# A change to a kernel

A Trainium2 kernel in raw Bass. Each change is traced through the code before it is run; then its result is given, and at the end why.

## The inputs

From the reference program:

~~~python
D_MODEL = 1024
BATCH = 1
SEQ = 1024
DEPTH = 1
DEC_BATCH = 8
DEC_SEQ = 4
PAST_LEN = 4096
PAGE_SIZE = 128
N_HEADS = 8
QK_NOPE = 64
QK_ROPE = 32
V_DIM = 64
Q_LORA = 384
KV_LORA = 256
CONV_DIM = 512
CONV_WIDTH = 31
D_FF = 2816
N_MEM = 256
MEM_HEADS = 4
MEM_HEAD_DIM = D_MODEL // MEM_HEADS
ROPE_BASE = 10000.0
EPS = 1e-6
QUERY_BLOCK = 128
NEG_INF = -1e30
ATTN_SCALE = (QK_NOPE + QK_ROPE) ** -0.5
MEM_SCALE = MEM_HEAD_DIM ** -0.5
D_IN = Q_LORA + KV_LORA + QK_ROPE + 2 * CONV_DIM
D_MIX = N_HEADS * V_DIM + CONV_DIM
kernel_name = 'hymba_mla_conformer_macaron_decoder_step'
~~~

The reference program's inputs, by name, type and shape:

~~~text
x_prompt: float32 [1, 1024, 1024]
x_sample: float32 [8, 4, 1024]
mem_prompt: float32 [1, 256, 1024]
cache_kv_latent: float32 [1, 320, 128, 256]
cache_k_rope: float32 [1, 320, 128, 32]
state_conv: float32 [1, 8, 30, 512]
cache_mem_k: float32 [1, 8, 256, 4, 256]
cache_mem_v: float32 [1, 8, 256, 4, 256]
page_table: int32 [8, 32]
ffn1_norm: float32 [1, 1024]
ffn1_w_gate: float32 [1, 1024, 2816]
ffn1_w_up: float32 [1, 1024, 2816]
ffn1_w_down: float32 [1, 2816, 1024]
mix_norm: float32 [1, 1024]
w_in: float32 [1, 1024, 1696]
q_norm: float32 [1, 384]
w_q_up: float32 [1, 384, 768]
kv_norm: float32 [1, 256]
w_k_up: float32 [1, 256, 8, 64]
w_v_up: float32 [1, 256, 8, 64]
conv_w: float32 [1, 31, 512]
conv_b: float32 [1, 512]
conv_ln_g: float32 [1, 512]
conv_ln_b: float32 [1, 512]
w_out: float32 [1, 1024, 1024]
cross_norm: float32 [1, 1024]
mem_norm: float32 [1, 1024]
w_cq: float32 [1, 1024, 1024]
w_mk: float32 [1, 1024, 1024]
w_mv: float32 [1, 1024, 1024]
w_co: float32 [1, 1024, 1024]
ffn2_norm: float32 [1, 1024]
ffn2_w_gate: float32 [1, 1024, 2816]
ffn2_w_up: float32 [1, 1024, 2816]
ffn2_w_down: float32 [1, 2816, 1024]
final_norm: float32 [1024]
~~~

## The kernel

This version passes the check below. Parts that the changes do not touch are left out, as marked.

~~~python
from contextlib import ExitStack
import numpy as np
import concourse.bass as bass
from concourse import mybir
F32 = mybir.dt.float32
F32R = mybir.dt.float32r
I32 = mybir.dt.int32
ALU = mybir.AluOpType
ACT = mybir.ActivationFunctionType
AX_X = mybir.AxisListType.X
P = 128
D_MODEL = 1024
SEQ = 1024
DEC_BATCH = 8
DEC_SEQ = 4
PAST_LEN = 4096
PAGE = 128
N_HEADS = 8
QK_NOPE = 64
QK_ROPE = 32
QK = QK_NOPE + QK_ROPE
V_DIM = 64
Q_LORA = 384
KV_LORA = 256
CONV_DIM = 512
CONV_WIDTH = 31
# ... lines 27 to 35 left out
NS = DEC_BATCH * DEC_SEQ
T = SEQ + NS
NTT = 3
TT = T // NTT
KC = D_MODEL // P
QT = SEQ // P
PAST = CONV_WIDTH - 1
# ... lines 43 to 52 left out
US = PAST + SEQ + DEC_BATCH * (PAST + DEC_SEQ)
U_S0 = PAST + SEQ
# ... lines 55 to 66 left out
G_LNG = 57
G_LNB = 61
N_G = 65
C_IDENT = 0
C_ONES = 128
C_CMASK = 256
C_ROT = 384
C_SEL = C_ROT + P
# ... lines 75 to 79 left out
C_SIN = C_COS + T
# ... lines 81 to 87 left out
    half = QK_ROPE // 2
# ... lines 89 to 108 left out
class Steps:
    def __init__(self, eng, sem):
        self.eng, self.sem, self.base, self.n, self.stack = eng, sem, 0, 0, []
    def mark(self, ins):
        ins.then_inc(self.sem, 1)
        self.n += 1
# ... lines 115 to 123 left out
def hybrid_layer(nc, a, o):
    ctx = ExitStack()
    with ctx:
        base0 = -(-nc.sbuf_base // 32) * 32
        limit = nc.sbuf_usable_end
        def at(name, shape, off, dt=F32):
            size = 4
            for s in shape[1:]:
                size *= s
            assert off + size <= limit, (name, off, size, limit)
            return nc.alloc_sbuf_tensor_at(name, shape, dt, offset=off)
        cur = [base0]
        def put(name, shape, dt=F32):
            off = cur[0]
# ... lines 138 to 142 left out
        x_off = cur[0]
# ... lines 144 to 152 left out
        gains = put("gains", [P, N_G])
        conv_w = put("conv_w", [P, 4, CONV_WIDTH])
        epsc = put("epsc", [P, 1])
# ... lines 156 to 159 left out
        c_s = put("c_s", [P, 2, NS])
        c_snat = put("c_snat", [P, KV_LORA])
        kr_s = put("kr_s", [P, NS])
        rest = cur[0]
        ident = const[:, C_IDENT:C_IDENT + P]
        ones = const[:, C_ONES:C_ONES + P]
        h_hi = at("h_hi", [P, KC, T], rest, F32R)
        h_lo = at("h_lo", [P, KC, T], rest + 4 * KC * T, F32R)
        h_end = rest + 8 * KC * T
        GMAX = max(FF_GROUPS)
        g_hi = at("g_hi", [P, GMAX, T], h_end, F32R)
        g_lo = at("g_lo", [P, GMAX, T], h_end + 4 * GMAX * T, F32R)
        tmp_ffn = h_end + 8 * GMAX * T
        x_in = at("x_in", [P, 2, D_MODEL], h_end)
# ... lines 174 to 183 stand in the diff
        nt_ffn = late_tiles("_ffn", tmp_ffn, tmp_ffn + 24 * TT, tmp_ffn + 36 * TT, tmp_ffn + 48 * TT)
        silu_t = at("silu_t", [P, NTT, TT], tmp_ffn)
        gated = at("gated", [P, NTT, TT], tmp_ffn + 12 * TT)
        z = at("z", [P, 6, T], h_end)
        z_end = h_end + 4 * 6 * T
        o_off = (limit - 4 * 9 * 512) // 32 * 32
# ... lines 190 to 202 stand in the diff
        st_in = at("st_in", [120, 2, CONV_DIM], x_off + 4 * 9 * (KV_LORA + QK_ROPE) + 4096)
# ... lines 204 to 220 stand in the diff
        SLOT = 4 * ROW_KEYS * KV_LORA
        kr_off = rest + SLOT
        c_off = [rest] + [kr_off + 8 * ROW_KEYS * QK_ROPE + n * SLOT for n in range(SLOTS - 1)]
        c_nat = [at("c_nat%d" % n, [P, ROW_KEYS, KV_LORA], off) for n, off in enumerate(c_off)]
        kr_nat = at("kr_nat", [P, 2, ROW_KEYS * QK_ROPE], kr_off)
# ... lines 226 to 274 left out
        ps = ctx.enter_context(nc.psum_tensor("ps", [P, 8, 512], F32))
# ... lines 276 to 289 left out
        def product(pe, out, slot, c0, m, hi, lo, start, stop, first_of_unit=False):
# ... lines 291 to 295 left out
        gains_in_d, pages_in, aux_landed, rows_done = (
            sem(n) for n in ("gains_landed_and_ring", "pages_in_and_ring", "aux_landed", "rows_done"))
# ... lines 298 to 307 left out
            sem(n) for n in ("u_sig", "u_mul", "st_dve", "krot_mm_and_st_pe", "kr_done", "kvt_pe_krs_mm_and_cst_pe", "kvt_act",
                             "cst_act", "ns_done", "k_mm", "k_act", "v_mm", "v_dve"))
        st_pe, krs_mm, cs_mmx = (krot_mm, NTT), (kvt_pe, QT + 1), (kvt_pe, QT + 2)
# ... lines 311 to 313 left out
        x_moved, ropes_in, wq_split = sem("x_kept_and_back"), sem("ropes_in_and_ring"), sem("wq_split")
# ... lines 315 to 338 left out
        steps = Steps(nc.vector, chain)
# ... lines 340 to 362 left out
        sin = const[0:QK_ROPE, C_SIN:C_SIN + T]
        rot4 = const[:, C_ROT:C_ROT + P]
        rot = const[QK_NOPE:QK, C_ROT + QK_NOPE:C_ROT + QK]
        sel = const[QK_NOPE:QK, C_SEL:C_SEL + QK_ROPE]
        sel4 = const[QK_NOPE:QK, C_SEL:C_SEL + P]
        fold = const[:, C_FOLD:C_FOLD + P]
        ident_r = const[QK_NOPE:QK, C_IDENT + QK_NOPE:C_IDENT + QK]
        un_done = sem("un_done")
        uy_f = uy[:, :, :].rearrange("p a b -> p (a b)")
# ... lines 372 to 397 left out
        xo_hi, xo_lo = ([x[:, 0:4, SEQ:T].rearrange("p (h c) n -> p c h n", c=2) for x in pair]
                        for pair in ((h_hi, hx_hi), (h_lo, hx_lo)))
        norm_ends = [0, 0, 0]
# ... lines 401 to 471 stand in the diff
                    dve.wait_ge(self.s_rt, self.ot + tt + 1)
# ... lines 473 to 491 stand in the diff
                                                         Norm.s_hi, Norm.s_lo)
            def __init__(self, g0, nt, hi, lo, early=True, split=True):
                self.g0, self.nt, self.rs, self.hi, self.lo, self.early = g0, nt, nt["rs"], hi, lo, early
                self.of, self.ot = norm_ends[:2]
                norm_ends[0] += KC * NTT
                norm_ends[1] += NTT
                if split:
                    self.splits_follow()
# ... lines 500 to 502 left out
            def split_done(self, tt, k=KC - 1):
                return self.s_lo, self.oh + (NTT * k + tt + 1 if self.early else KC * tt + k + 1)
# ... lines 505 to 545 left out
            def sum(self, pe, tt):
                pe.wait_ge(self.s_acc, self.of + NTT * (KC - 1) + tt + 1 if self.of else KC * (tt + 1))
                if tt >= 2:
                    pe.wait_ge(self.s_rt, self.ot + tt - 1)
                pe.matmul(ps[:, 6 + tt % 2, 0:TT], ones, self.nt["acc"][:, tt, :], start=True, stop=True).then_inc(self.s_ms, KC)
# ... lines 551 to 553 left out
            def root(self, act, tt):
                act.wait_ge(self.s_ms, self.of + KC * (tt + 1))
                if tt >= 2:
                    act.wait_ge(self.s_rs, self.ot + tt - 1)
                act.activation(self.nt["rt"][:, tt % 2, :], ps[:, 6 + tt % 2, 0:TT], ACT.Sqrt, bias=epsc[:, 0:1],
                               scale=1.0 / D_MODEL).then_inc(self.s_rt, 1)
# ... lines 560 to 565 left out
            def low(self, dve, tt, k):
                dve.wait_ge(self.s_hi, self.oh + (NTT * k + tt + 1 if self.early else KC * tt + k + 1))
                dve.scalar_tensor_tensor(
                    out=self.lo(k, tt * TT, TT), in0=x_res[:, k, tt * TT:(tt + 1) * TT],
                    scalar=gains[:, self.g0 + k:self.g0 + k + 1], in1=self.hi(k, tt * TT, TT).bitcast(F32),
                    op0=ALU.mult, op1=ALU.subtract).then_inc(self.s_lo, 1)
# ... lines 572 to 596 left out
            def __init__(self, nth, u0, norm, nxt, wg, wu, wd):
                self.u0, self.wg, self.wu, self.wd = u0, wg, wu, wd
                self.oc, self.od, self.nth = nth * self.CHUNKS, nth * self.DOWNS, nth
                self.norm, self.nxt = norm, nxt
# ... lines 601 to 667 left out
            def act(self, act):
                self.norm.roots(act)
                for r in range(FF_ROUNDS):
                    for gi, (c0, n) in enumerate(FF_SIZES):
                        with act.Fori(0, n) as c:
                            chunk = r * FF_SPAN + c0 + c
                            for tt in range(NTT):
                                act.wait_ge(self.gate_scaled, self.oc + NTT * chunk + tt + NTT + 1)
                                act.activation(silu_t[:, tt, :], silu_t[:, tt, :], ACT.Silu).then_inc(self.silu_done, 1)
                            for tt in range(NTT):
                                act.wait_ge(self.mul_done, self.oc + NTT * chunk + tt + NTT + 1)
                                act.activation(g_hi[:, bass.ds(c, 1), tt * TT:(tt + 1) * TT], gated[:, tt:tt + 1, :],
                                               ACT.Copy).then_inc(self.ghi_done, 1)
                for k in range(KC):
                    value = 2 * NTT + self.od + self.DOWNS - NTT * KC + NTT * k
                    if self.nth == 0:
                        self.nxt.taken_up(act, k, self.x_ready, value)
                        continue
                    for tt in range(NTT):
                        act.wait_ge(self.x_ready, value + tt + 1)
                        self.nxt.square(act, k, tt)
                    for tt in range(NTT):
                        x = x_res[:, k, tt * TT:(tt + 1) * TT]
                        act.wait_ge(self.nxt.s_sq, self.nxt.of + NTT * k + tt + 1)
                        act.activation(x, x, ACT.Copy, scale=gains[:, G_FINAL + k:G_FINAL + k + 1]).then_inc(y_gained[0], 1)
# ... lines 693 to 761 left out
        class OutProjection:
            mm_done, taken = sem("linear_mm"), sem("linear_taken")
            BLOCKS = 2 * KC
            def __init__(self, nth, name, u0, nxt, hi, lo):
                self.nxt, self.u0, self.o, self.hi, self.lo = nxt, u0, nth * NTT * self.BLOCKS, hi, lo
                self.w = a[name][0].rearrange("(k p) f -> p k f", p=P)
# ... lines 768 to 809 left out
            def act(self, act):
                for mb in range(KC):
                    self.nxt.taken_up(act, mb, self.taken, self.o + 2 * NTT + NTT * KC + NTT * mb)
# ... lines 813 to 822 left out
        ffn1_n = LateNorm(G_FFN1, nt_ffn, h_high, h_low, early=False)
        mix_n = LateNorm(G_MIX, nt_ffn, h_high, h_low)
# ... lines 825 to 835 stand in the diff
        fin_n = LateNorm(G_FINAL, nt_ffn, None, None, split=False)
        w_co = OutProjection(1, "w_co", U_CO, ffn2_n, hc_high, hc_low)
        ffn2 = FFN(1, U_FFN2, ffn2_n, fin_n, a["ffn2_w_gate"][0], a["ffn2_w_up"][0], a["ffn2_w_down"][0])
        TOK = [(t * P, P) for t in range(QT)] + [(SEQ, NS)]
# ... lines 840 to 842 left out
        def _(sp):
            sp.dma_start(const[:, :], a["const"]).then_inc(const_in, 16)
            for i, (c0, w) in enumerate(TOK):
                if i >= 2:
                    sp.wait_ge(xt_done, 2 * (i - 1))
                src = a["x_prompt"][0, c0:c0 + w, :] if i < QT else a["x_sample"].rearrange("b t d -> (b t) d")
# ... lines 849 to 866 left out
            for m, cols in enumerate([0, P, 2 * P, 3 * P, 4 * P, KR0]):
                sp.wait_ge(w_split, U_WIN + m - 1)
                sp.dma_start(dst[m % 2], wr[:, :, cols:cols + P]).then_inc(w_landed[m % 2], 16)
                if m == 1:
                    sp.wait_ge(*ffn1.done())
                    sp.dma_start(x_keep, x_res[:, :, :].rearrange("p k t -> p (k t)")).then_inc(x_moved, 16)
            with sp.Fori(0, 4) as j:
# ... lines 874 to 896 stand in the diff
            sp.wait_ge(cs_stored, 16 * CS_DMAS)
            sp.wait_ge(ropes_in, 16 * N_HEADS)
            for r in range(2):
                sp.wait_ge(rope_done, NTT * (r + 1))
                for n in range(4):
                    sp.dma_start(q_all[QK_NOPE:QK, 4 * r + n, :], qr_raw[n * QK_ROPE:(n + 1) * QK_ROPE, r, :]).then_inc(ropes_in, 16)
            sp.wait_ge(v_mm, QT)
            sp.dma_start(wk_raw, a["w_k_up"][0].rearrange("(k p) h d -> p k (h d)", p=P)).then_inc(aux_landed, 16)
            sp.wait_ge(ql_mm, 3)
            sp.dma_start(mem_in[:, :, :], a["mem_prompt"][0].rearrange("(t p) d -> p t d", p=P)).then_inc(aux_landed, 16)
# ... lines 907 to 937 left out
            def ring_load(g):
                b, c = g // 4, g % 4
                src = a["cache_mem_k" if c < 2 else "cache_mem_v"][0, b].rearrange("(t p) h d -> t p (h d)", p=P)[c % 2]
# ... lines 941 to 968 left out
        def _(pool):
# ... lines 970 to 977 left out
            def low_part(m, s, w=1024):
                pool.wait_ge(w_hi_done, 2 * m + s + 1)
                pool.tensor_tensor(w_lo[:, s, 0:w], w_raw[:, s, 0:w], w_hi[:, s, 0:w].bitcast(F32),
                                   ALU.subtract).then_inc(w_split, 1)
            pool.wait_ge(const_in, 16)
            split(0, 0, True)
            split(0, 1, True)
# ... lines 985 to 993 stand in the diff
                pool.wait_ge(wq_landed[k % 2], WQ_LANDED[k % 2] + 16 * (k // 2 + 1))
                raw = raw.rearrange("p (h c) -> p h c", c=QK)
                parts = [(raw[:, :, c0:c1], *(x[:, k, N_HEADS * c0:N_HEADS * c1].rearrange("p (h c) -> p h c", h=N_HEADS)
                                             for x in (wq_hi, wq_lo))) for c0, c1 in ((0, QK_NOPE), (QK_NOPE, QK))]
                for src, hi, _ in parts:
                    pool.tensor_copy(hi, src).then_inc(wq_split, 1)
                for n, (src, hi, lo) in enumerate(parts):
                    pool.wait_ge(wq_split, 4 * k + n + 1)
                    pool.tensor_tensor(lo, src, hi.bitcast(F32), ALU.subtract).then_inc(wq_split, 1)
# ... lines 1003 to 1028 left out
        def _(pe):
# ... lines 1030 to 1048 left out
            def in_unit(m, s):
                pe.wait_ge(w_split, U_WIN + 2 * m + s + 1)
                for tt in range(NTT):
                    pe.wait_ge(z_dve, NTT * (2 * m + s) + tt + 1)
                    for k in range(KC):
                        mm = mix_n.product(pe, ps[:, NTT * s + tt, 0:TT], s, k, tt)
                    mm.then_inc(z_mm, 1)
            for s in range(2):
                in_unit(0, s)
                mix_n.sums_after(pe, s)
            with pe.Fori(1, 3) as m:
# ... lines 1060 to 1066 stand in the diff
                        if s == 0:
                            pe.wait_ge(z_dve, 8 * NTT - 4 + 4 * j + (1, 2, 4)[tt])
                        else:
                            pe.wait_ge(gate_rs, NTT * j + tt + 1)
                        for k in range(KC):
# ... lines 1072 to 1111 stand in the diff
                for k in range(2):
                    mm = product(pe, ps[:, i % 4, :], 0, k * 512 + (i // 2) * P, P,
# ... lines 1114 to 1121 stand in the diff
                for k in range(2):
                    hi, lo = (x[:, k, t * P:(t + 1) * P] for x in (ckv_hi, ckv_lo))
                    w = [x[:, 1, k * 512:(k + 1) * 512] for x in (w_hi, w_lo)]
                    mm = pe.matmul(ps[:, 4 + t % 2, :], hi, w[0], start=(k == 0), stop=False)
# ... lines 1126 to 1130 left out
            pe.wait_ge(*q_n.split_all())
            pe.wait_ge(k_act, 2 * N_HEADS)
            pe.wait_ge(v_dve, QT)
            pe.wait_ge(cs_act, 2)
            pe.wait_ge(wq_split, 12)
            def q_group(i):
                rope, n, tt = QG[i]
# ... lines 1138 to 1144 stand in the diff
                    pe.matmul(out, w[0], hi, start=(k == 0), stop=False)
                    pe.matmul(out, w[0], lo, start=False, stop=False)
                    mm = pe.matmul(out, w[1], hi, start=False, stop=(k == 2))
# ... lines 1148 to 1181 left out
            def values(i):
                t, hs = SETS[i]
                half, first, _ = half_of(i)
# ... lines 1185 to 1545 left out
        def _(act):
            for i, (c0, w) in enumerate(TOK):
                act.wait_ge(xt_done, 2 * i + 1)
                act.activation(x_res[:, 0:4, c0:c0 + w],
                               ps[:, 2 * (i % 2), :].rearrange("p (k n) -> p k n", k=4)[:, :, 0:w],
                               ACT.Copy).then_inc(xt_act, 1)
# ... lines 1552 to 1558 left out
                for k in range(KC):
                    ffn1_n.high(act, tt, k)
# ... lines 1561 to 1588 stand in the diff
                          a["state_conv"][0, :, DEC_SEQ:PAST, :].rearrange("b w c -> b (w c)")).then_inc(cs_stored, 16)
# ... lines 1590 to 1603 stand in the diff
                if rope:
                    act.activation(qr_raw[:, n, cols], ps[:, i % 6, 0:TT], ACT.Copy, scale=ATTN_SCALE).then_inc(q_ev, 1)
                    continue
                if n == 0 and tt == 0:
                    act.wait_ge(kv_stored, 16 * 4)
                    act.wait_ge(cs_stored, 16 * CS_DMAS)
                    act.wait_ge(st_dve, 8)
                    act.wait_ge(ropes_in, 16 * N_HEADS)
# ... lines 1612 to 1614 left out
            def exps(i):
# ... lines 1616 to 1619 left out
                for g in range(len(SETS[i][1])):
                    act.activation(p_t[:, i % 3, g * n:(g + 1) * n], set_scores(i)[:, g, :], ACT.Exp,
                                   bias=neg_max(i)[:, g:g + 1], scale=1.0).then_inc(exp_done, 1)
# ... lines 1623 to 1644 left out
            def d_exp(b, d):
# ... lines 1646 to 1649 left out
                if d < 2:
                    rows, out, src = P, p_soft[:, d * 512:(d + 1) * 512], ps[:, 4 + d, :]
                else:
                    rows, out, src = NS, p_soft[0:NS, 1024:1024 + NS], s_new[:, b, :]
# ... lines 1654 to 1820 left out
        def _(dve):
# ... lines 1822 to 1843 left out
            rs = mix_n.rs
            steps.mark(dve.memset(uy[:, 1:5, 0:PAST], 0.0))
            def z_scaled(m, s, tt):
                dve.wait_ge(z_mm, 2 * NTT * m + NTT * s + tt + 1)
                dve.tensor_tensor(z[:, bass.ds(2 * m + s, 1), tt * TT:(tt + 1) * TT], ps[:, NTT * s + tt:NTT * s + tt + 1, 0:TT],
                                  rs[:, tt:tt + 1, :], ALU.mult).then_inc(z_dve, 1)
# ... lines 1850 to 1854 left out
                    z_scaled(0, s, tt)
            with dve.Fori(1, 3) as m:
# ... lines 1857 to 1875 stand in the diff
                    dve.tensor_tensor(sig_t[:, tt, :], ps[:, NTT + tt, 0:TT], rs[:, tt, :], ALU.mult).then_inc(gate_rs, 1)
# ... lines 1877 to 1912 stand in the diff
            dve.tensor_scalar(rows[:, :], pages[:, :], float(ROWS), const[:, C_ROW:C_ROW + 1], ALU.mult,
                              ALU.add).then_inc(rows_done, 1)
# ... lines 1915 to 2226 left out
def kernel(**inputs):
# ... lines 2228 to 2236 left out
    a["const"] = nc.dram_tensor("in_const", (P, N_C), F32, kind="ExternalInput").ap()
# ... lines 2238 to 2241 left out
~~~

## The check

Each version is built for the chip and then run in the instruction-level simulator with its race detector on. The run must end, and the outputs must be finite and agree with the reference within bounds. A version can fail by a data race, a semaphore race, a deadlock, NaN or inf, wrong values, a read of memory that it has not written, or a refusal by the build. The simulator fills memory that was never written with NaN and refuses most reads of bytes that still belong to an earlier tile.

## Change 1, to the kernel above

~~~diff
--- before.py
+++ after.py
@@ -174,10 +174,6 @@
         vrows = at("vrows", [N_G, P], h_end + 8192)
         cwrows = at("cwrows", [CONV_WIDTH, CONV_DIM], h_end + 8192 + 512)
         y_out = at("y_out", [P, QT + 1, D_MODEL], rest)
-        def norm_tiles(tag, off):
-            sz = 4 * TT
-            return dict(sq=at("sq" + tag, [P, 4, TT], off), xn=at("xn" + tag, [P, 4, TT], off + 4 * sz),
-                        rt=at("rt" + tag, [P, 2, TT], off + 8 * sz), rs=at("rs" + tag, [P, 2, TT], off + 10 * sz))
         def late_tiles(tag, squares, factors, sums, roots):
             return dict(sq=at("sq" + tag, [P, NTT, TT], squares), rs=at("rs" + tag, [P, NTT, TT], factors),
                         acc=at("acc" + tag, [P, NTT, TT], sums), rt=at("rt" + tag, [P, 2, TT], roots))
@@ -190,13 +186,16 @@
         uy_off = o_off - 4 * 5 * US
         uy_off = uy_off // 32 * 32
         o_nat = at("o_nat", [P, QT + 1, N_HEADS * V_DIM], o_off)
-        nt_mix = norm_tiles("_mix", o_off)
+        nt_mix = dict(sq=at("sq_mix", [P, 3, TT], uy_off), rt=at("rt_mix", [P, 2, TT], o_off + 32 * TT), rs=at("rs_mix", [P, 2, TT], o_off + 40 * TT))
         uy = at("uy", [P, 5, US], uy_off)
         assert z_end <= uy_off, (z_end, uy_off)
+        XS = x_off + 4 * 9 * (KV_LORA + QK_ROPE) + 8704 + 4 * T
         cq_hi = at("cq_hi", [P, 3, T], rest, F32R)
-        cq_lo = at("cq_lo", [P, 3, T], rest + 12 * T, F32R)
-        ckv_hi = at("ckv_hi", [P, 2, T], rest + 24 * T, F32R)
-        ckv_lo = at("ckv_lo", [P, 2, T], rest + 32 * T, F32R)
+        cq_lo0 = at("cq_lo0", [P, T], rest + 12 * T, F32R)
+        cq_lo12 = at("cq_lo12", [P, 2, T], h_end + 4 * T, F32R)
+        ckv_hi = at("ckv_hi", [P, 2, T], XS, F32R)
+        ckv_lo = at("ckv_lo", [P, 2, T], h_end + 12 * T, F32R)
+        assert XS + 8 * T <= x_off + 4 * KC * T
         kv_stage = at("kv_stage", [P, QT + 1, KV_LORA], x_off)
         kr_stage = at("kr_stage", [P, QT + 1, QK_ROPE], x_off + 4 * 9 * KV_LORA)
         u_stage = at("u_stage", [NS, 2, CONV_DIM], x_off + 4 * 9 * (KV_LORA + QK_ROPE))
@@ -204,17 +203,19 @@
         u_new = at("u_new", [P, 4, NS], x_off + 4 * 9 * (KV_LORA + QK_ROPE) + 8192)
         kr_f = at("kr_f", [P, T], x_off + 4 * 9 * (KV_LORA + QK_ROPE) + 8704)
         q_all = at("q_all", [QK, N_HEADS, T], x_off)
-        v_all = at("v_all", [P, QT, N_HEADS, V_DIM + 1], rest + 40 * T)
-        v_end = rest + 40 * T + 4 * QT * N_HEADS * (V_DIM + 1)
+        v_all = at("v_all", [P, QT, N_HEADS, V_DIM + 1], rest + 20480)
+        v_end = rest + 20480 + 4 * QT * N_HEADS * (V_DIM + 1)
         k_all = at("k_all", [QK, N_HEADS, SEQ], v_end)
         assert v_end + 4 * N_HEADS * SEQ <= uy_off, (v_end, uy_off)
         wq_hi = at("wq_hi", [P, 3, N_HEADS * QK], o_off, F32R)
         wq_lo = at("wq_lo", [P, 3, N_HEADS * QK], o_off + 12 * N_HEADS * QK, F32R)
-        qr_raw = at("qr_raw", [P, 2, T], rest + 24 * T)
-        qr_rot = at("qr_rot", [P, 2, TT], rest + 32 * T)
-        p_t = at("p_t", [P, 3, SEQ], rest + 20480)
-        pt_t = at("pt_t", [P, 2, SEQ], rest + 32768)
-        assert 32768 + 8 * SEQ <= 40 * T
+        k_end = v_end + 4 * N_HEADS * SEQ
+        assert 16 * T <= 20480 and k_end <= h_end + 4 * T
+        qr_raw = at("qr_raw", [P, 2, T], h_end + 12 * T)
+        qr_rot = at("qr_rot", [P, 2, TT], h_end + 20 * T)
+        p_t = at("p_t", [P, 3, SEQ], -(-k_end // 32) * 32)
+        pt_t = at("pt_t", [P, 2, SEQ], -(-k_end // 32) * 32 + 12 * SEQ)
+        assert -(-k_end // 32) * 32 + 20 * SEQ <= uy_off and h_end + 20 * T + 8 * TT <= uy_off
         sig_t = at("sig_t", [P, NTT, TT], o_off)
         rope_t = at("rope_t", [P, TT], o_off + 12 * 4 * TT)
         assert 13 * 4 * TT <= 4 * 9 * 512
@@ -401,71 +402,57 @@
         class Norm:
             s_sq, s_ms, s_rt, s_rs, s_xn, s_hi, s_lo = (
                 sem("norm_" + s) for s in ("squares", "sums", "roots", "recips", "scaled", "hi", "lo"))
-            def __init__(self, n, width, g0, tiles, nt, src, hi=None, lo=None, inplace=None, ready=(), pool_low=False):
-                self.pool_low = pool_low
+            def __init__(self, n, width, g0, tiles, nt, src, hi, lo, by_plane):
                 self.n, self.width, self.g0, self.tiles, self.nt = n, width, g0, tiles, nt
-                self.src, self.hi, self.lo, self.inplace, self.ready = src, hi, lo, inplace, ready
+                self.src, self.hi, self.lo = src, hi, lo
                 self.of, self.ot, self.oh = norm_ends
                 norm_ends[0] += n * len(tiles)
                 norm_ends[1] += len(tiles)
-                norm_ends[2] += n * len(tiles) if hi else 0
-            def split_done(self, tt):
-                return self.s_lo, self.oh + (tt + 1) * self.n
+                norm_ends[2] += n * len(tiles)
+                self.split_order = ([(tt, k) for k in range(n) for tt in range(NTT)] if by_plane else
+                                    [(tt, k) for tt in range(NTT) for k in range(n)])
             def scaled_all(self):
                 return self.s_xn, self.of + self.n * len(self.tiles)
+            def split_planes(self, k):
+                return self.s_lo, self.oh + max(i for i, (_, kk) in enumerate(self.split_order) if kk <= k) + 1
             def split_all(self):
-                return self.split_done(len(self.tiles) - 1)
-            def xn(self, k, tt):
-                c0, w = self.tiles[tt]
-                if self.inplace:
-                    return self.inplace(k, c0, w)
-                return self.nt["xn"][:, (tt * self.n + k) % 4, 0:w]
+                return self.s_lo, self.oh + len(self.split_order)
             def squares(self, act, tt):
                 c0, w = self.tiles[tt]
                 for k in range(self.n):
+                    i = self.of + tt * self.n + k
+                    sq = tt * self.n + k
+                    if sq >= 3:
+                        act.wait_ge(self.s_ms, i - 2)
+                    act.activation(self.nt["sq"][:, sq % 3, 0:w], self.src(k, c0, w), ACT.Square).then_inc(self.s_sq, 1)
+            def root(self, act, tt):
+                act.wait_ge(self.s_ms, self.of + (tt + 1) * self.n)
+                if tt >= 2:
+                    act.wait_ge(self.s_rs, self.ot + tt - 1)
+                w = self.tiles[tt][1]
+                act.activation(self.nt["rt"][:, tt % 2, 0:w], ps[:, 6 + tt % 2, 0:w], ACT.Sqrt,
+                               bias=epsc[:, 0:1], scale=1.0 / self.width).then_inc(self.s_rt, 1)
+            def highs(self, act):
+                for tt, k in self.split_order:
+                    c0, w = self.tiles[tt]
+                    act.wait_ge(self.s_xn, self.of + tt * self.n + k + 1)
+                    act.activation(self.hi(k, c0, w), self.src(k, c0, w), ACT.Copy).then_inc(self.s_hi, 1)
+            def sum(self, pe, tt):
+                w = self.tiles[tt][1]
+                if tt >= 2:
+                    pe.wait_ge(self.s_rt, self.ot + tt - 1)
+                for k in range(self.n):
                     i = tt * self.n + k
-                    if i >= 4:
-                        act.wait_ge(self.s_ms, self.of + i - 3)
-                    act.activation(self.nt["sq"][:, i % 4, 0:w], self.src(k, c0, w), ACT.Square).then_inc(self.s_sq, 1)
-            def act(self, act):
-                for s, v in self.ready:
-                    act.wait_ge(s, v)
-                self.squares(act, 0)
-                for tt, (c0, w) in enumerate(self.tiles):
-                    act.wait_ge(self.s_ms, self.of + (tt + 1) * self.n)
-                    if tt >= 2:
-                        act.wait_ge(self.s_rs, self.ot + tt - 1)
-                    act.activation(self.nt["rt"][:, tt % 2, 0:w], ps[:, 6 + tt % 2, 0:w], ACT.Sqrt,
-                                   bias=epsc[:, 0:1], scale=1.0 / self.width).then_inc(self.s_rt, 1)
-                    if tt + 1 < len(self.tiles):
-                        self.squares(act, tt + 1)
-                    if self.hi:
-                        for k in range(self.n):
-                            act.wait_ge(self.s_xn, self.of + tt * self.n + k + 1)
-                            act.activation(self.hi(k, c0, w), self.xn(k, tt), ACT.Copy).then_inc(self.s_hi, 1)
-            def pe(self, pe):
-                for tt, (c0, w) in enumerate(self.tiles):
-                    if tt >= 2:
-                        pe.wait_ge(self.s_rt, self.ot + tt - 1)
-                    for k in range(self.n):
-                        i = tt * self.n + k
-                        pe.wait_ge(self.s_sq, self.of + i + 1)
-                        pe.matmul(ps[:, 6 + tt % 2, 0:w], ones, self.nt["sq"][:, i % 4, 0:w],
-                                  start=(k == 0), stop=(k == self.n - 1)).then_inc(self.s_ms, 1)
-            def low(self, eng, i):
-                tt, k = i // self.n, i % self.n
-                c0, w = self.tiles[tt]
-                eng.wait_ge(self.s_hi, self.oh + i + 1)
-                eng.tensor_tensor(self.lo(k, c0, w), self.xn(k, tt), self.hi(k, c0, w).bitcast(F32),
-                                  ALU.subtract).then_inc(self.s_lo, 1)
-            def pool(self, pool):
-                for i in range(len(self.tiles) * self.n):
-                    self.low(pool, i)
-            def dve(self, dve):
-                for s, v in self.ready:
-                    dve.wait_ge(s, v)
-                def low(i):
-                    self.low(dve, i)
+                    pe.wait_ge(self.s_sq, self.of + i + 1)
+                    pe.matmul(ps[:, 6 + tt % 2, 0:w], ones, self.nt["sq"][:, i % 3, 0:w],
+                              start=(k == 0), stop=(k == self.n - 1)).then_inc(self.s_ms, 1)
+            def lows(self, pool):
+                for i, (tt, k) in enumerate(self.split_order):
+                    c0, w = self.tiles[tt]
+                    pool.wait_ge(self.s_hi, self.oh + i + 1)
+                    pool.tensor_tensor(self.lo(k, c0, w), self.src(k, c0, w), self.hi(k, c0, w).bitcast(F32),
+                                       ALU.subtract).then_inc(self.s_lo, 1)
+            def scale(self, dve):
                 for tt, (c0, w) in enumerate(self.tiles):
                     if tt >= 2:
                         dve.wait_ge(self.s_xn, self.of + (tt - 1) * self.n)
@@ -473,19 +460,9 @@
                     dve.reciprocal(self.nt["rs"][:, tt % 2, 0:w], self.nt["rt"][:, tt % 2, 0:w]).then_inc(self.s_rs, 1)
                     dve.wait_ge(self.s_rs, self.ot + tt + 1)
                     for k in range(self.n):
-                        i = tt * self.n + k
-                        if self.hi and not self.pool_low and i >= 4:
-                            dve.wait_ge(self.s_lo, self.oh + i - 3)
-                        dve.scalar_tensor_tensor(
-                            out=self.xn(k, tt), in0=self.src(k, c0, w), scalar=gains[:, self.g0 + k:self.g0 + k + 1],
-                            in1=self.nt["rs"][:, tt % 2, 0:w], op0=ALU.mult, op1=ALU.mult).then_inc(self.s_xn, 1)
-                        if self.hi and not self.pool_low and i >= 2:
-                            low(i - 2)
-                if self.hi and not self.pool_low:
-                    total = len(self.tiles) * self.n
-                    low(total - 2)
-                    low(total - 1)
-                    dve.wait_ge(*self.split_all())
+                        y = self.src(k, c0, w)
+                        dve.scalar_tensor_tensor(out=y, in0=y, scalar=gains[:, self.g0 + k:self.g0 + k + 1],
+                                                 in1=self.nt["rs"][:, tt % 2, 0:w], op0=ALU.mult, op1=ALU.mult).then_inc(self.s_xn, 1)
         TILES = [(t * TT, TT) for t in range(NTT)]
         class LateNorm:
             s_sq, s_ms, s_rt, s_rs, s_acc, s_hi, s_lo = (Norm.s_sq, Norm.s_ms, Norm.s_rt, Norm.s_rs, Norm.s_xn,
@@ -825,11 +802,11 @@
         ffn1 = FFN(0, 0, ffn1_n, mix_n, a["ffn1_w_gate"][0], a["ffn1_w_up"][0], a["ffn1_w_down"][0])
         z_dve, z_mm, gate_rs = sem("z_dve"), sem("z_mm"), sem("conv_gate_scaled")
         kv_n = Norm(2, KV_LORA, G_KV, TILES, nt_mix, lambda k, c0, w: z[:, 3 + k, c0:c0 + w],
-                    lambda k, c0, w: ckv_hi[:, k, c0:c0 + w], lambda k, c0, w: ckv_lo[:, k, c0:c0 + w],
-                    inplace=lambda k, c0, w: z[:, 3 + k, c0:c0 + w], pool_low=True)
+                    lambda k, c0, w: ckv_hi[:, k, c0:c0 + w], lambda k, c0, w: ckv_lo[:, k, c0:c0 + w], False)
+        def cq_low(k, c0, w):
+            return cq_lo12[:, k - 1, c0:c0 + w] if k else cq_lo0[:, c0:c0 + w]
         q_n = Norm(3, Q_LORA, G_Q, TILES, nt_mix, lambda k, c0, w: z[:, k, c0:c0 + w],
-                   lambda k, c0, w: cq_hi[:, k, c0:c0 + w], lambda k, c0, w: cq_lo[:, k, c0:c0 + w],
-                   inplace=lambda k, c0, w: z[:, k, c0:c0 + w], pool_low=True)
+                   lambda k, c0, w: cq_hi[:, k, c0:c0 + w], cq_low, True)
         cross_n = LateNorm(G_CROSS, nt_cross, hc_high, hc_low)
         w_out = OutProjection(0, "w_out", U_OUT, cross_n, h_high, h_low)
         ffn2_n = LateNorm(G_FFN2, nt_ffn, h_high, h_low)
@@ -874,23 +851,21 @@
                 for s in range(2):
                     sp.wait_ge(w_split, U_WIN + 6 + 2 * j + s - 1)
                     sp.dma_start(dst[s], wr[:, :, bass.ds(j * P + A0 + s * CONV_DIM, P)]).then_inc(w_landed[s], 16)
+            sp.wait_ge(x_moved, 16)
+            sp.dma_start(st_in[:, :, :], a["state_conv"][0].rearrange("(a b) w c -> (b w) a c", a=2)).then_inc(aux_landed, 16)
             for s, name in enumerate(("w_k_up", "w_v_up")):
                 sp.wait_ge(w_split, U_KV + s - 1)
                 sp.dma_start(w_raw[:, s, :].rearrange("p (k f) -> p k f", k=2),
                              a[name][0].rearrange("(k p) h d -> p k (h d)", p=P)).then_inc(w_landed[s], 16)
-            sp.wait_ge(z_mm, 14 * NTT)
-            sp.wait_ge(x_moved, 16)
-            sp.dma_start(st_in[:, :, :], a["state_conv"][0].rearrange("(a b) w c -> (b w) a c", a=2)).then_inc(aux_landed, 16)
             for k in range(3):
                 if k < 2:
                     sp.wait_ge(w_split, U_KV + k + 1)
                 else:
                     sp.wait_ge(wq_split, 4)
                 sp.dma_start(w_raw[:, k % 2, 0:N_HEADS * QK], a["w_q_up"][0, k * P:(k + 1) * P, :]).then_inc(wq_landed[k % 2], 16)
+            sp.wait_ge(z_mm, 14 * NTT)
             sp.wait_ge(kr_done, NTT)
-            sp.wait_ge(ns_done, 3)
-            sp.wait_ge(kvt_act, 2 * (QT + 1))
-            sp.wait_ge(*q_n.split_all())
+            sp.wait_ge(*q_n.split_planes(0))
             for h in range(N_HEADS):
                 sp.dma_start(k_all[QK_NOPE:QK, h, :], kr_f[QK_NOPE:QK, 0:SEQ]).then_inc(ropes_in, 16)
             sp.wait_ge(kv_stored, 16 * 4)
@@ -985,9 +960,11 @@
             with pool.Fori(1, U_KV // 2) as m:
                 split(m, 0)
                 split(m, 1)
+            pool.wait_ge(kvt_pe, QT + 1)
+            pool.wait_ge(ns_done, 1)
+            kv_n.lows(pool)
             split(U_KV // 2, 0)
-            kv_n.pool(pool)
-            q_n.pool(pool)
+            q_n.lows(pool)
             split(U_KV // 2, 1)
             for k in range(3):
                 raw = w_raw[:, k % 2, 0:N_HEADS * QK]
@@ -1060,7 +1037,56 @@
                 for s in range(2):
                     in_unit(m, s)
             pe.wait_ge(z_dve, 8 * NTT)
-            with pe.Fori(0, 4) as j:
+            def keys_turned_rope(tt):
+                c0, w = TILES[tt]
+                if tt >= 2:
+                    pe.wait_ge(kr_done, tt - 1)
+                pe.matmul(ps[0:QK_ROPE, 6 + tt % 2, 0:w], rot, z[QK_NOPE:QK, 5, c0:c0 + w], start=True, stop=True).then_inc(krot_mm, 1)
+            def kv_turned(i):
+                c0, w = TOK[i]
+                if i == 0:
+                    pe.wait_ge(q_n.s_rt, q_n.ot + NTT)
+                    pe.wait_ge(*kv_n.scaled_all())
+                if i >= 2:
+                    pe.wait_ge(kvt_act, 2 * (i - 1))
+                for k in range(2):
+                    pe.transpose(ps[0:w, 6 + i % 2, k * P:(k + 1) * P], z[:, 3 + k, c0:c0 + w], ident)
+                pe.transpose(ps[0:w, 6 + i % 2, 256:256 + QK_ROPE], kr_f[QK_NOPE:QK, c0:c0 + w], ident_r).then_inc(kvt_pe, 1)
+            def state_turned(half):
+                pe.wait_ge(kvt_act, 2 * (QT + 1))
+                pe.wait_ge(aux_landed, 16)
+                if half:
+                    pe.wait_ge(ns_done, 3)
+                for k in range(4):
+                    mm = pe.transpose(ps[:, 6 + half, k * 120:(k + 1) * 120], st_in[:, half, k * P:(k + 1) * P],
+                                      ident[0:120, 0:120])
+                mm.then_inc(st_pe[0], 1)
+            def between(n):
+                if n == 0:
+                    keys_turned_rope(0)
+                    keys_turned_rope(1)
+                elif n == 2:
+                    keys_turned_rope(2)
+                elif n == 4:
+                    pe.wait_ge(kr_done, NTT)
+                    kv_n.sum(pe, 0)
+                    kv_n.sum(pe, 1)
+                elif n == 5:
+                    kv_n.sum(pe, 2)
+                elif n == 7:
+                    pe.wait_ge(kv_n.s_rt, kv_n.ot + NTT)
+                    q_n.sum(pe, 0)
+                    q_n.sum(pe, 1)
+                elif n == 8:
+                    q_n.sum(pe, 2)
+                elif 12 <= n <= 12 + QT:
+                    kv_turned(n - 12)
+                elif n == 21:
+                    pe.wait_ge(kvt_act, 2 * QT)
+                    pe.matmul(ps[0:QK_ROPE, 7, 0:NS], sel, kr_f[QK_NOPE:QK, SEQ:T], start=True, stop=True).then_inc(krs_mm[0], 1)
+                elif n >= 22:
+                    state_turned(n - 22)
+            for j in range(4):
                 for s in range(2):
                     pe.wait_ge(w_split, U_WIN + 6 + 2 * j + s + 1)
                     for tt in range(NTT):
@@ -1072,40 +1098,11 @@
                             mm = product(pe, ps[:, NTT * s + tt, 0:TT], s, k * P, P, h_hi[:, k, tt * TT:(tt + 1) * TT],
                                          h_lo[:, k, tt * TT:(tt + 1) * TT], k == 0, k == KC - 1, tt == 0 and k == 0)
                         mm.then_inc(z_mm, 1)
-            pe.wait_ge(u_mul, 20)
-            pe.wait_ge(u_sig, 15)
-            for tt, (c0, w) in enumerate(TILES):
-                pe.matmul(ps[0:QK_ROPE, 2 + tt, 0:w], rot, z[QK_NOPE:QK, 5, c0:c0 + w], start=True,
-                          stop=True).then_inc(krot_mm, 1)
-            kv_n.pe(pe)
-            q_n.pe(pe)
-            pe.wait_ge(aux_landed, 16)
-            for half in range(2):
-                for k in range(4):
-                    mm = pe.transpose(ps[:, half, k * 120:(k + 1) * 120], st_in[:, half, k * P:(k + 1) * P],
-                                      ident[0:120, 0:120])
-                mm.then_inc(st_pe[0], 1)
-            pe.wait_ge(st_dve, 8)
-            pe.wait_ge(kr_done, NTT)
-            pe.wait_ge(*kv_n.scaled_all())
-            for i, (c0, w) in enumerate(TOK):
-                if i >= 2:
-                    pe.wait_ge(kvt_act, 2 * (i - 1))
-                for k in range(2):
-                    pe.transpose(ps[0:w, i % 2, k * P:(k + 1) * P], z[:, 3 + k, c0:c0 + w], ident)
-                pe.transpose(ps[0:w, i % 2, 256:256 + QK_ROPE], kr_f[QK_NOPE:QK, c0:c0 + w], ident_r).then_inc(kvt_pe, 1)
-            pe.matmul(ps[0:QK_ROPE, 5, 0:NS], sel, kr_f[QK_NOPE:QK, SEQ:T], start=True, stop=True).then_inc(krs_mm[0], 1)
-            pe.wait_ge(q_n.s_rt, q_n.ot + NTT)
-            for k in range(4):
-                mm = pe.transpose(ps[0:PAST, 6, k * P:(k + 1) * P], uy[:, 1 + k, SEQ:SEQ + PAST], ident)
-            mm.then_inc(cs_mmx[0], 1)
-            pe.wait_ge(un_done, 4)
-            for k in range(4):
-                mm = pe.transpose(ps[0:NS, 7, k * P:(k + 1) * P], u_new[:, k, :], ident)
-            mm.then_inc(cs_mmx[0], 1)
+                        between(6 * j + 3 * s + tt)
+            pe.wait_ge(z_dve, 8 * NTT + 16)
+            pe.wait_ge(gate_rs, 5 * NTT)
             pe.wait_ge(*kv_n.split_all())
             pe.wait_ge(w_split, U_KV + 1)
-            pe.wait_ge(kvt_act, 2 * (QT + 1))
             for i in range(N_HEADS):
                 if i >= 4:
                     pe.wait_ge(k_act, 2 * (i - 3))
@@ -1114,8 +1111,16 @@
                                  ckv_hi[:, k, (i % 2) * 512:(i % 2 + 1) * 512],
                                  ckv_lo[:, k, (i % 2) * 512:(i % 2 + 1) * 512], k == 0, k == 1, i == 0 and k == 0)
                 mm.then_inc(k_mm, 1)
+            pe.wait_ge(u_mul, 20)
+            pe.wait_ge(st_dve, 8)
+            for k in range(4):
+                mm = pe.transpose(ps[0:PAST, 6, k * P:(k + 1) * P], uy[:, 1 + k, SEQ:SEQ + PAST], ident)
+            mm.then_inc(cs_mmx[0], 1)
+            pe.wait_ge(un_done, 4)
+            for k in range(4):
+                mm = pe.transpose(ps[0:NS, 7, k * P:(k + 1) * P], u_new[:, k, :], ident)
+            mm.then_inc(cs_mmx[0], 1)
             pe.wait_ge(w_split, U_KV + 2)
-            pe.wait_ge(ns_done, 3)
             for t in range(QT):
                 if t >= 2:
                     pe.wait_ge(v_dve, t - 1)
@@ -1138,7 +1143,7 @@
                 if i >= 6:
                     pe.wait_ge(q_ev, Q_EV[i - 5])
                 for k in range(3):
-                    hi, lo = (x[:, k, tt * TT:(tt + 1) * TT] for x in (cq_hi, cq_lo))
+                    hi, lo = cq_hi[:, k, tt * TT:(tt + 1) * TT], cq_low(k, tt * TT, TT)
                     c0 = N_HEADS * QK_NOPE + n * P if rope else n * P
                     w = [x[:, k, c0:c0 + P] for x in (wq_hi, wq_lo)]
                     out = ps[:, i % 6, 0:TT]
@@ -1561,28 +1566,56 @@
             ffn1.act(act)
             mix_n.roots(act)
             act.nop().then_inc(u_sig, NTT)
-            with act.Fori(0, 4) as j:
+            def sigmoids(j):
                 for tt in range(NTT):
                     act.wait_ge(gate_rs, NTT * j + tt + NTT + 1)
                     act.activation(sig_t[:, tt, :], sig_t[:, tt, :], ACT.Sigmoid).then_inc(u_sig, 1)
-            act.wait_ge(u_mul, 20)
+            def kv_taken(i):
+                c0, w = TOK[i]
+                act.wait_ge(kvt_pe, i + 1)
+                act.activation(kv_stage[0:w, i, :], ps[0:w, 6 + i % 2, 0:KV_LORA], ACT.Copy).then_inc(kvt_act, 1)
+                act.activation(kr_stage[0:w, i, :], ps[0:w, 6 + i % 2, 256:256 + QK_ROPE], ACT.Copy).then_inc(kvt_act, 1)
             act.wait_ge(z_dve, 8 * NTT)
-            kv_n.act(act)
-            q_n.act(act)
+            kv_n.squares(act, 0)
+            kv_n.squares(act, 1)
+            kv_n.root(act, 0)
+            kv_n.squares(act, 2)
+            kv_n.root(act, 1)
+            sigmoids(0)
+            kv_n.root(act, 2)
+            q_n.squares(act, 0)
+            q_n.squares(act, 1)
+            q_n.root(act, 0)
+            q_n.squares(act, 2)
+            q_n.root(act, 1)
+            sigmoids(1)
+            q_n.root(act, 2)
             act.wait_ge(x_moved, 16)
-            for i, (c0, w) in enumerate(TOK):
-                act.wait_ge(kvt_pe, i + 1)
-                act.activation(kv_stage[0:w, i, :], ps[0:w, i % 2, 0:KV_LORA], ACT.Copy).then_inc(kvt_act, 1)
-                act.activation(kr_stage[0:w, i, :], ps[0:w, i % 2, 256:256 + QK_ROPE], ACT.Copy).then_inc(kvt_act, 1)
-            act.wait_ge(cs_mmx[0], cs_mmx[1] + 1)
-            act.activation(u_stage[0:PAST, 0, :], ps[0:PAST, 6, :], ACT.Copy).then_inc(cs_act, 1)
-            act.wait_ge(cs_mmx[0], cs_mmx[1] + 2)
-            act.activation(u_stage[0:NS, 1, :], ps[0:NS, 7, :], ACT.Copy).then_inc(cs_act, 1)
+            kv_n.highs(act)
+            for i in range(5):
+                kv_taken(i)
+            sigmoids(2)
+            for i in range(5, QT + 1):
+                kv_taken(i)
+            sigmoids(3)
             act.wait_ge(kvt_act, 2 * (QT + 1))
             act.dma_start(o[2][0, 0].rearrange("(t p) c -> p t c", p=P), kv_stage[:, 0:QT, :]).then_inc(kv_stored, 16)
             act.dma_start(o[3][0, 0].rearrange("(t p) c -> p t c", p=P), kr_stage[:, 0:QT, :]).then_inc(kv_stored, 16)
             act.dma_start(o[7][0].rearrange("b t c -> (b t) c"), kv_stage[0:NS, QT, :]).then_inc(kv_stored, 16)
             act.dma_start(o[8][0].rearrange("b t c -> (b t) c"), kr_stage[0:NS, QT, :]).then_inc(kv_stored, 16)
+            act.wait_ge(z_mm, 14 * NTT)
+            q_n.highs(act)
+            for i in range(N_HEADS):
+                if i == N_HEADS - 2:
+                    act.wait_ge(*q_n.split_planes(0))
+                act.wait_ge(k_mm, i + 1)
+                for n in range(2):
+                    act.activation(k_all[0:QK_NOPE, i // 2 * 2 + n, (i % 2) * 512:(i % 2 + 1) * 512],
+                                   ps[n * QK_NOPE:(n + 1) * QK_NOPE, i % 4, :], ACT.Copy).then_inc(k_act, 1)
+            act.wait_ge(cs_mmx[0], cs_mmx[1] + 1)
+            act.activation(u_stage[0:PAST, 0, :], ps[0:PAST, 6, :], ACT.Copy).then_inc(cs_act, 1)
+            act.wait_ge(cs_mmx[0], cs_mmx[1] + 2)
+            act.activation(u_stage[0:NS, 1, :], ps[0:NS, 7, :], ACT.Copy).then_inc(cs_act, 1)
             act.wait_ge(cs_act, 2)
             act.dma_start(o[4][0, 0], u_stage[0:PAST, 0, :]).then_inc(cs_stored, 16)
             act.dma_start(o[9][0, :, 0:PAST - DEC_SEQ, :].rearrange("b w c -> b (w c)"),
@@ -1590,14 +1623,6 @@
             for b in range(DEC_BATCH):
                 act.dma_start(o[9][0, b, PAST - DEC_SEQ:PAST, :],
                               u_stage[b * DEC_SEQ:(b + 1) * DEC_SEQ, 1, :]).then_inc(cs_stored, 16)
-            act.wait_ge(ns_done, 3)
-            act.wait_ge(*q_n.split_all())
-            act.wait_ge(kr_done, NTT)
-            for i in range(N_HEADS):
-                act.wait_ge(k_mm, i + 1)
-                for n in range(2):
-                    act.activation(k_all[0:QK_NOPE, i // 2 * 2 + n, (i % 2) * 512:(i % 2 + 1) * 512],
-                                   ps[n * QK_NOPE:(n + 1) * QK_NOPE, i % 4, :], ACT.Copy).then_inc(k_act, 1)
             for i, (rope, n, tt) in enumerate(QG):
                 cols = slice(tt * TT, (tt + 1) * TT)
                 act.wait_ge(qp_mm, i + 1)
@@ -1857,19 +1882,20 @@
                 for s in range(2):
                     for tt in range(NTT):
                         z_scaled(m, s, tt)
-            with dve.Fori(0, 4) as j:
-                def conv_input(tt):
-                    n = min(TT, SEQ - tt * TT)
-                    parts = [(uy[:, bass.ds(j + 1, 1), PAST + tt * TT:PAST + tt * TT + n], lambda x: x[:, tt:tt + 1, 0:n])]
-                    if n < TT:
-                        parts.append((uy_f[:, bass.ds((j + 1) * US + U_S0, US - U_S0)].rearrange(
-                            "p (b w) -> p b w", b=DEC_BATCH)[:, :, PAST:PAST + DEC_SEQ],
-                            lambda x: x[:, tt, n:TT].rearrange("p (b w) -> p b w", b=DEC_BATCH)))
-                    return parts
+            def conv_input(j, tt):
+                n = min(TT, SEQ - tt * TT)
+                parts = [(uy[:, bass.ds(j + 1, 1), PAST + tt * TT:PAST + tt * TT + n], lambda x: x[:, tt:tt + 1, 0:n])]
+                if n < TT:
+                    parts.append((uy_f[:, bass.ds((j + 1) * US + U_S0, US - U_S0)].rearrange(
+                        "p (b w) -> p b w", b=DEC_BATCH)[:, :, PAST:PAST + DEC_SEQ],
+                        lambda x: x[:, tt, n:TT].rearrange("p (b w) -> p b w", b=DEC_BATCH)))
+                return parts
+            def conv_values(j):
                 for tt in range(NTT):
                     dve.wait_ge(z_mm, 6 * NTT + 2 * NTT * j + tt + 1)
-                    for u, cut in conv_input(tt):
+                    for u, cut in conv_input(j, tt):
                         dve.tensor_tensor(u, cut(ps), cut(rs), ALU.mult).then_inc(z_dve, 1)
+            def conv_gates(j):
                 for tt in range(NTT):
                     dve.wait_ge(z_mm, 6 * NTT + 2 * NTT * j + NTT + tt + 1)
                     dve.wait_ge(u_mul, 4 * j + (1, 2, 4)[tt])
@@ -1877,36 +1903,45 @@
                 dve.wait_ge(z_dve, 8 * NTT + 4 * (j + 1))
                 for tt in range(NTT):
                     dve.wait_ge(u_sig, NTT * j + tt + NTT + 1)
-                    for u, cut in conv_input(tt):
+                    for u, cut in conv_input(j, tt):
                         dve.tensor_tensor(u, u, cut(sig_t), ALU.mult).then_inc(u_mul, 1)
+            conv_values(0)
             dve.wait_ge(x_moved, 16)
             for tt, (c0, w) in enumerate(TILES):
                 dve.wait_ge(krot_mm, tt + 1)
                 if tt:
                     dve.wait_ge(kr_done, tt)
-                steps.mark(dve.tensor_tensor(rope_t[QK_NOPE:QK, 0:w], ps[0:QK_ROPE, 2 + tt, 0:w], sin[:, c0:c0 + w], ALU.mult))
+                steps.mark(dve.tensor_tensor(rope_t[QK_NOPE:QK, 0:w], ps[0:QK_ROPE, 6 + tt % 2, 0:w], sin[:, c0:c0 + w], ALU.mult))
                 x = z[QK_NOPE:QK, 5, c0:c0 + w]
                 steps.mark(dve.tensor_tensor(x, x, cos[:, c0:c0 + w], ALU.mult))
                 steps.wait()
                 dve.tensor_tensor(kr_f[QK_NOPE:QK, c0:c0 + w], x, rope_t[QK_NOPE:QK, 0:w], ALU.add).then_inc(kr_done, 1)
-            kv_n.dve(dve)
-            q_n.dve(dve)
-            for half in range(2):
-                dve.wait_ge(st_pe[0], st_pe[1] + half + 1)
-                for k in range(4):
-                    old = uy[:, 1 + k, U_S0:US].rearrange("p (b w) -> p b w", b=DEC_BATCH)[:, 4 * half:4 * half + 4, 0:PAST]
-                    dve.tensor_copy(old, ps[:, half, k * 120:(k + 1) * 120].rearrange("p (b w) -> p b w", b=4))\
-                       .then_inc(st_dve, 1)
-            dve.wait_ge(u_mul, 20)
-            for k in range(4):
-                new = uy[:, 1 + k, U_S0:US].rearrange("p (b w) -> p b w", b=DEC_BATCH)[:, :, PAST:]
-                dve.tensor_copy(u_new[:, k, :].rearrange("p (b w) -> p b w", b=DEC_BATCH), new).then_inc(un_done, 1)
+            conv_gates(0)
+            kv_n.scale(dve)
+            conv_values(1)
+            conv_gates(1)
+            q_n.scale(dve)
+            conv_values(2)
+            conv_gates(2)
+            conv_values(3)
             dve.wait_ge(*kv_n.scaled_all())
             dve.tensor_copy(c_s[:, :, :], z[:, 3:5, SEQ:T]).then_inc(ns_done, 1)
             dve.wait_ge(kvt_act, 2 * (QT + 1))
             dve.tensor_copy(c_snat[0:NS, :], kv_stage[0:NS, QT, :]).then_inc(ns_done, 1)
             dve.wait_ge(krs_mm[0], krs_mm[1] + 1)
             dve.tensor_copy(kr_s[0:QK_ROPE, :], ps[0:QK_ROPE, 5, 0:NS]).then_inc(ns_done, 1)
+            conv_gates(3)
+            for half in range(2):
+                dve.wait_ge(st_pe[0], st_pe[1] + half + 1)
+                for k in range(4):
+                    old = uy[:, 1 + k, U_S0:US].rearrange("p (b w) -> p b w", b=DEC_BATCH)[:, 4 * half:4 * half + 4, 0:PAST]
+                    dve.tensor_copy(old, ps[:, 6 + half, k * 120:(k + 1) * 120].rearrange("p (b w) -> p b w", b=4))\
+                       .then_inc(st_dve, 1)
+            dve.wait_ge(u_mul, 20)
+            for k in range(4):
+                new = uy[:, 1 + k, U_S0:US].rearrange("p (b w) -> p b w", b=DEC_BATCH)[:, :, PAST:]
+                dve.tensor_copy(u_new[:, k, :].rearrange("p (b w) -> p b w", b=DEC_BATCH), new).then_inc(un_done, 1)
+            dve.wait_ge(z_mm, 14 * NTT)
             steps.mark(dve.memset(v_all[:, :, :, V_DIM:V_DIM + 1], 1.0))
             dve.wait_ge(pages_in, 16 * HALF_PAGES)
             dve.wait_ge(const_in, 16)
~~~

### Trace

1. Hunks in order.
- Layout: `sq_mix` moves to `uy_off` (3 slots). `cq_lo` is split in two. `ckv_hi` goes into the x region at `XS`, and `ckv_lo` goes over z planes 3 and 4. `v_all`, `k_all`, `p_t`, `pt_t`, `qr_raw` and `qr_rot` move.
- `Norm` is rewritten: in-place scaling, pieces `squares`, `root`, `highs`, `sum`, `lows`, `scale`, and a three-slot square ring.
- `kv_n`, `q_n`: new arguments, `cq_low`.
- SP: the `st_in` load moves earlier, the `z_mm` wait later, and the gate for the rope copies changes.
- Pool: `kv_n.lows` is placed before the KV splits.
- PE: the loop over j is unrolled with `between(n)`; rope, sums, transposes and state use banks 6 and 7.
- PE, ACT: key evictions and conv-state transposes are reordered.
- ACT: sigmoids are interleaved with roots and `kv_taken`.
- DVE: `conv_values`, `conv_gates` and scales are interleaved; the `kr_f` input bank becomes 6 + tt%2, the state bank 6 + half.

2. Square tiles. T = 1056, TT = 352, US = 30+1024+8*34 = 1326. `sq_mix` takes 3*352 = 1056 floats at `uy_off`, less than plane 0 of `uy` (1326). The conv loop writes planes 1 to 4 through `bass.ds(j + 1, 1)`. `rt_mix` starts at o_off+32*TT and `rs_mix` at +40*TT, ending at +48*TT, where `rope_t` starts. `sig_t` ends at +12*TT. These are disjoint.

3. Square ring over kv_n (n = 2). Entries 0 to 2 need no wait; entry 3 waits `s_ms >= of+1`, so slot 0 has been consumed. Last entry 5 waits of+3, the matmul of entry 2. For q_n, entry 0 has no wait, but ACT has passed `kv_n.root(act, 2)`, which waits all six sums. The ring holds.

4. Could PE and ACT block each other? At n=4 (j=0, s=1, tt=1) PE waits `kr_done` 3. DVE reaches it after `conv_values(0)` with krot from n=0 and 2. At n=7 PE waits all kv roots. ACT's `root(2)` follows `sigmoids(0)`, which needs gates from n=3..5, and needs `s_rs` from DVE's first kv scale, which follows `conv_gates(0)`. All of those come before n=7. At n=12 PE waits all q roots; `root(2)` needs `sigmoids(1)` (gates n=9..11) and the first q scale after `conv_gates(1)`. Satisfied.

5. Middle and last trips. At n=19, `kv_turned(7)` waits `kvt_act` 12, hence `kv_taken(5)`, which follows `sigmoids(2)` and gates n=15..17. Present. At n=21 PE waits `kvt_act` 16, meaning items 0 to 7 are taken; item 8 was turned at n=20. At n=23 `state_turned(1)` waits `ns_done` 3, for which DVE needs z_mm up to n=20, `kvt_act` 18 and the krs matmul at n=21. No cycle appears.

6. Do the kv halves clobber z? `ckv_lo` starts at h_end+12T, exactly z plane 3. `lows` reads the same elements it replaces. Other readers are the transposes, for which Pool waits `kvt_pe >= QT+1`, and the `c_s` copy, for which it waits `ns_done >= 1`. ACT highs are waited per element through `s_hi`. `ckv_hi` lies in x, and ACT waits `x_moved` first. Likewise `cq_hi` lies over `h_hi`, and ACT waits `z_mm >= 14*NTT` before `q_n.highs`.

7. Banks 6 and 7. Rope tt=2 reuses bank 6 after `kr_done >= 1`. `kv_n.sum` starts after `kr_done` 3. `q_n.sum` starts after all kv roots, `kv_turned(0)` after all q roots. The pair of stage transposes alternates 6 and 7 behind `kvt_act`. The state transpose for half 0 (bank 6) waits `kvt_act` 18, which covers item 8.

8. The sample rope keys. The producer is now `pe.matmul(ps[0:QK_ROPE, 7, 0:NS], sel, kr_f[QK_NOPE:QK, SEQ:T]...).then_inc(krs_mm[0], 1)` at n=21. Its count is right: `kvt_pe` goes from QT+1 to QT+2, and DVE waits `krs_mm[1] + 1` = QT+2. Is the consumer on the same bank? It reads `dve.tensor_copy(kr_s[0:QK_ROPE, :], ps[0:QK_ROPE, 5, 0:NS])`. That is bank 5, an unchanged context line. The result in bank 7 is never copied.

9. What is in bank 5 then? The conv units write `ps[:, NTT * s + tt, 0:TT]`, so s=1, tt=2 gives bank 5. At the read it holds the j=2 gate product, or is being filled by the j=3 one. PE issues n=21, then unit tt=1 into bank 4, then `state_turned(0)`, then unit tt=2 into bank 5. Before that last unit it waits `gate_rs >= NTT*3+2+1` = 12. With the initial 3, that is met by `conv_gates(2)`, which DVE performs before the kr_s copy. The `kvt_act` 18 wait at n=22 is an ACT event. The only wait on the copy, `ns_done` 3, is in `state_turned(1)` at n=23, after the bank 5 matmuls. So nothing places the DVE read of bank 5 before the PE write.

10. Is it ordered the other way? DVE waits only krs (n=21) before the copy; `conv_gates(3)`, which waits z_mm for n=23, comes after it. Neither direction is ordered. The bytes overlap in partitions 0 to 31, columns 0 to 31. The Trainium skill's PSUM page says TensorE writing and VectorE reading one bank and quadrant together is a collision, and asks for a semaphore guard per bank.

11. Values. Whichever way the race falls, `kr_s` gets gate products in place of the rotated keys of the 32 new tokens; these are finite and wrong. That would be seen only at the final comparison, while the access pair is met in the conv loop.

12. Remaining places. The key product banks 0 to 3 follow `z_dve` 40 and `gate_rs` 15, so the last products have been read. `cs` transposes use banks 6 and 7 after `st_dve` 8. `ident_r` and `kr_f` share partitions 64 to 95. Pool waiting for `kvt_pe` sits after all in-unit splits only if the omitted `U_KV` ends them there; those lines are left out.

13. Weighing: the certain fault is the bank mismatch for `kr_s`. It gives both an unordered read of bank 5 against the j=3 gate matmuls and wrong rope keys. With the race detector on, the unordered pair should be reported before outputs are compared; wrong values are the second possibility if the detector judges only actual timing.

Verdict before the run: it fails with a data race (chance of passing: 3 in 100).

### Result

The version failed with a data race.

~~~text
RaceCondition: Single-core race (core 0)
WRITE(rt_mix_80) without proper synchronization with prior op READ(rt_mix_80) which is DVE instruction #523, but this WRITE is only synchronized with DVE instructions through #517.
Prior Instruction I-14414 : DVE Reciprocal wait:S[norm_roots]>=9 out=[dt.float32@rs_mix_81_set:[[704, 128], [1, 352]]] in=[dt.float32@rt_mix_80_set:[[704, 128], [1, 352]]]  update:S[norm_recips]++1
Current Instruction I-11486 : ACT Activation wait:S[norm_sums]>=57 out=[dt.float32@rt_mix_80_set:[[704, 128], [1, 352]]] in=[dt.float32@ps_set+3072:[[4096, 128], [1, 352]], dt.float32@epsc_56_set:[[1, 128], [1, 1]], 0.0026041666666666665, 0] func=ActivationFunctionType.Sqrt  update:S[norm_roots]++1
~~~

## Trying a fix

`norm_sums>=57` belongs to the current instruction, the ACT Sqrt. `ffn1_n` and `mix_n` add 24 sums each and `kv_n` adds 6, so `q_n.of` is 54 and 57 is `q_n.root(act, 0)`. The prior DVE reciprocal waits `norm_roots>=9`, which is `kv_n` tile 2. Both use slot 0 of `rt_mix`. ACT has waited only for the first KV reciprocal, in `kv_n.root(act, 2)`; with three DVE instructions per tile that is #517, and tile 2 is #523. The change dropped the interleaved `highs`, whose `s_xn` waits had ordered this. Tile 0 must wait `s_rs >= self.ot`, which also frees slot 1. Two further faults need mending: `kr_s` reads bank 5 although its product is in bank 7 (steps 8 to 11), and Pool writes `wq_hi` over `sig_t` without any wait for `conv_gates(3)`, formerly ordered by ACT's `u_mul` 20.

~~~diff
--- before.py
+++ after.py
@@ -431,4 +431,6 @@
                     act.wait_ge(self.s_rs, self.ot + tt - 1)
                 w = self.tiles[tt][1]
+                if tt == 0:
+                    act.wait_ge(self.s_rs, self.ot)
                 act.activation(self.nt["rt"][:, tt % 2, 0:w], ps[:, 6 + tt % 2, 0:w], ACT.Sqrt,
                                bias=epsc[:, 0:1], scale=1.0 / self.width).then_inc(self.s_rt, 1)
@@ -966,4 +968,5 @@
             split(U_KV // 2, 0)
             q_n.lows(pool)
+            pool.wait_ge(u_mul, 20)
             split(U_KV // 2, 1)
             for k in range(3):
@@ -1930,5 +1933,5 @@
             dve.tensor_copy(c_snat[0:NS, :], kv_stage[0:NS, QT, :]).then_inc(ns_done, 1)
             dve.wait_ge(krs_mm[0], krs_mm[1] + 1)
-            dve.tensor_copy(kr_s[0:QK_ROPE, :], ps[0:QK_ROPE, 5, 0:NS]).then_inc(ns_done, 1)
+            dve.tensor_copy(kr_s[0:QK_ROPE, :], ps[0:QK_ROPE, 7, 0:NS]).then_inc(ns_done, 1)
             conv_gates(3)
             for half in range(2):
~~~

The root wait covers all three KV reciprocals, and `kv_n.root(act, 2)` precedes it, so DVE can supply them without a cycle. Bank 7 holds the sample rope keys until `ns_done` 3 lets `state_turned(1)` write. Pool's `u_mul` wait needs only conv work whose weights are already split. The remaining risk is the moved tiles: `sq_mix`, `p_t` and `qr_raw` overlay regions whose other users stand partly in left-out lines, so a hidden race is possible. Chance of passing: 72 in 100.

The patched version failed with a data race.

~~~text
RaceCondition: Single-core race (core 0)
READ(uy_82) without proper synchronization with prior op WRITE(uy_82) which is DVE instruction #574, but this READ is only synchronized with DVE instructions through #573.
Prior Instruction I-14519 : DVE TensorCopy wait:S[krot_mm_and_st_pe]>=4 out=[dt.float32@uy_82_set+2380:[[6630, 128], [34, 4], [1, 30]]] in=[dt.float32@ps_set+3072:[[4096, 128], [1, 120]]]  update:S[st_dve]++1
Current Instruction I-14538 : DVE TensorScalarPtr out=[dt.float32@uy_82_set:[[6630, 128], [1, 1296]]] in=[dt.float32@uy_82_set+1326:[[6630, 128], [1, 1296]], dt.float32@conv_w_55_set:[[124, 128], [1, 1]], dt.float32@gains_54_set+53:[[65, 128], [1, 1]]] op0=AluOpType.mult reverse0=False op1=AluOpType.add reverse1=False apply_transpose=False is_tensor_scalar_addr=False is_scalar_tensor_tensor=False is_tensor_tensor_scan=False negate_second_output=False  update:S[conv_steps]++1
~~~

### A second try, on top of the first

The first fault, on `rt_mix`, is gone, and one that it hid shows. DVE #574 is the `st_dve` copy for half 0, k 0: its output begins at 2380, which is US + `U_S0`, 1326 + 1054. The current DVE instruction reads plane 1 of `uy` from 1326 over 1296 elements, so it meets those bytes. DVE has synchronised only through #573, the last `u_mul` product, by `u_mul` 20. Before the change PE waited `st_dve` 8 ahead of the KV transposes, so DVE's wait for `kvt_act` 18 returned that completion to DVE. The change moved the copies behind this wait. DVE needs `st_dve` 8 before the convolution. The four `u_new` copies read the same planes and lost no wait of their own, but are as little settled, so `un_done` 4 is added against likely later writes of those planes.

~~~diff
--- before.py
+++ after.py
@@ -1945,4 +1945,6 @@
                 new = uy[:, 1 + k, U_S0:US].rearrange("p (b w) -> p b w", b=DEC_BATCH)[:, :, PAST:]
                 dve.tensor_copy(u_new[:, k, :].rearrange("p (b w) -> p b w", b=DEC_BATCH), new).then_inc(un_done, 1)
+            dve.wait_ge(st_dve, 8)
+            dve.wait_ge(un_done, 4)
             dve.wait_ge(z_mm, 14 * NTT)
             steps.mark(dve.memset(v_all[:, :, :, V_DIM:V_DIM + 1], 1.0))
~~~

Both counts come from DVE copies issued just before the waits: two halves of four, and four. They add no dependence on another engine, so no deadlock follows, and all state columns are complete before the convolution reads them. The left-out convolution and attention may have relied on other orderings that the change moved, such as the PE conv-state transposes before planes are overwritten, or `p_t` over `cq_lo12`; those remain the main risk. Chance of passing: 66 in 100.

The patched version passed the check.

The run confirms the waits on `rt_mix` and `uy` together with the bank 7 read; the patched version was not run on a chip. The patch cures both reported races. No run tested bank 7, Pool's `u_mul` wait or `un_done` alone, and `un_done` rests on left-out lines. Pool's wait also holds back `split(U_KV // 2, 1)`, which does not touch `sig_t`, so it stands earlier than that hazard needs. The first try says that the change dropped the interleaved `highs`; it moved them, those of `kv_n` to after `q_n.root(act, 2)`.

## Why change 1 failed

A ring shared by two norms needs the second norm's first write to wait for the first norm's last read of that slot; `if tt >= 2` guards only within one norm. ACT's `s_xn` waits used to give this. On a chip DVE could take the reciprocal of the q root for kv tile 2; this was not run. For the second race, the Trainium skill's VectorE page says that DVE order alone does not make a read after a write safe.

The trace in hindsight. The outcome was forecast rightly, but by another cause. Steps 8 to 10 decided it: the bank 5 read. That fault is real in the code, but no message names it, and its effect alone was not run. The patched version reads bank 7.

Step 13, "the unordered pair should be reported before outputs are compared", does not match the run: the reported pair was on `rt_mix`.

Step 3 checked only the square ring across the two norms, where kv's `root(2)` does wait for sum 54. Step 4 counted `s_rs` only for deadlock, and step 7 followed banks 6 and 7, so no step tested the `rt` slots across norms. Nor did a step ask what ordered the moved state copies before the convolution that reads `uy`, or Pool's writes of `wq_hi` after the last reads of `sig_t`.

Step 12 rested on left-out lines for `U_KV`. The patched version's pass shows no deadlock there.

To carry over. When two users of one small ring are interleaved and a later stage's waits move away, check the second user's first writes of each slot against the first user's last reads, with absolute semaphore values; a guard like `tt >= 2` covers only its own user. When a producer moves past a wait, check whether that wait also ordered its later readers, on the same engine too.
